# A change to a kernel

A Trainium2 kernel in raw Bass. Each change is traced through the code before it is run; then its result is given, and at the end why.

## The inputs

From the reference program:

~~~python
D_MODEL = 1024
BATCH = 1
SEQ = 256
DEPTH = 2
N_HEADS = 8
N_KV_HEADS = 2
HEAD_DIM = 64
Q_PER_KV = N_HEADS // N_KV_HEADS
ATTN_WIDTH = N_HEADS * HEAD_DIM
KV_WIDTH = N_KV_HEADS * HEAD_DIM
N_BRANCH = 3
CMP_LEN = 32
CMP_STRIDE = 16
CMP_HIDDEN = 128
SEL_LEN = 64
SEL_TOPK = 16
N_LOCAL_SEL = 2
WINDOW = 512
Q_BLOCK = 64
CONV_WIDTH = D_MODEL // 2
CONV_KERNEL = 31
MIX_WIDTH = ATTN_WIDTH + CONV_WIDTH
IN_WIDTH = ATTN_WIDTH + 6 * KV_WIDTH + N_HEADS * N_BRANCH + 2 * CONV_WIDTH
ROPE_THETA = 500000.0
ROPE_DIM = HEAD_DIM // 4
D_FF = 7 * D_MODEL // 2
N_EXPERTS = 8
TOP_K = 2
MOE_BLOCK = 128
EPS = 1e-6
MEM_LEN = 256
MLA_HEADS = 6
MLA_NOPE = 64
MLA_ROPE = 32
MLA_V = 64
MLA_Q_RANK = 256
MLA_KV_RANK = 128
ROPE_THETA_2 = 10000.0
DIFF_HEADS = 6
DIFF_HD = 32
MOBA_HEADS = 4
MOBA_HD = 64
MOBA_BLOCK = 256
MOBA_TOPK = 3
MOBA_Q_CHUNK = 32
Q_BLOCK_2 = 128
CROSS_HEADS = 4
CROSS_HD = D_MODEL // CROSS_HEADS
D_FF_2 = 4 * D_MODEL
NEG = -1e30
N_ALIBI = DIFF_HEADS + MOBA_HEADS
def setup_inputs(seed=0):
    out = dict(first_inputs(seed))
    for name, value in second_inputs(seed + 1).items():
        if name != "x":
            out[name + "_2"] = value
    return out
def setup_inputs(seed=0):
    import zlib
    import numpy as np
    out = dict(_drawn_inputs(seed))
    spreads = {}
    factors = {'q_norm_g': 4.873,
     'k_norm_g': 3.84,
     'cmp_pos_k': 6.464,
     'attn_norm_2': 4.487,
     'mla_q_norm_2': 8.0,
     'mla_kv_norm_2': 8.0,
     'diff_lambda_q1_2': 5.278,
     'diff_lambda_k1_2': 8.0,
     'diff_sub_norm_2': 7.083,
     'cross_norm_2': 8.0,
     'mem_norm_2': 8.0,
     'mlp_norm_2': 2.89,
     'final_norm_2': 2.845}
    for name, (base, spread) in spreads.items():
        noise = np.random.default_rng([zlib.crc32(name.encode()), seed]).standard_normal(out[name].shape)
        drawn = base * np.exp(spread * noise) if base else spread * noise
        out[name] = jnp.asarray(drawn.astype(out[name].dtype))
    for name, factor in factors.items():
        out[name] = (out[name] * factor).astype(out[name].dtype)
    return out
~~~

## The kernel

This version passes the check below. Parts that the changes do not touch are left out, as marked.

~~~python
from contextlib import ExitStack
import numpy as np
import concourse.bass as bass
from concourse import mybir
F32 = mybir.dt.float32
F32R = mybir.dt.float32r
I32 = mybir.dt.int32
U32 = mybir.dt.uint32
ALU = mybir.AluOpType
ACT = mybir.ActivationFunctionType
AX = mybir.AxisListType.X
P = 128
S = 256
T = S // P
D = 1024
KC = D // P
LAYERS = 2
EPS = 1e-6
MASKED = -1e30
BANK = 512
HEADS, KV_HEADS, HD = 8, 2, 64
QPK = HEADS // KV_HEADS
ATTN_W = HEADS * HD
CMP_LEN, CMP_STRIDE, CMP_HID = 32, 16, 128
NCMP = (S - CMP_LEN) // CMP_STRIDE + 1
# ... lines 26 to 32 stand in the diff
F1 = 3584
J1 = F1 // 512
EXPERTS = 8
SLOTS = P
MLA_H, NOPE, MROPE, MLA_V, QRANK, KVR = 6, 64, 32, 64, 256, 128
DIFF_H, DIFF_D = 6, 32
MOBA_H = 4
CROSS_H, CROSS_D = 4, 256
CKV0, KR0, DQ0, DK0, DV0, MQ0, MK0, MV0 = 256, 384, 416, 800, 1184, 1568, 1824, 2080
IN2 = 2336
J2 = 4096 // 512
SLOPES = [2.0 ** (-8.0 * (h + 1) / (DIFF_H + MOBA_H)) for h in range(DIFF_H + MOBA_H)]
RING = 7
SPLITS = 3
AHEAD = SPLITS - 1
PRIMED = 2
BY_HALF = ((0, 0), (0, 1), (1, 0), (1, 1))
BY_TILE = ((0, 0), (1, 0), (0, 1), (1, 1))
PIECE = 2048
HALF = KC // 2
MOE_PIECES = 6 * J1
MOE_HALVES = 4 * J1
C1 = dict(attn=0, ffn=8, cb=16, lng=20, lnb=24, cw=28)
C1W = 28 + CC * TAPS
C2 = dict(attn=0, cross=8, mem=16, mlp=24, qn=32, kvn=34)
C2W = 35
B1W = 4 * HD
B2W = HD + 4 * DIFF_D
class Count:
    def __init__(self):
        self.raw = self.split = self.piece = self.half = self.lin = self.turn = self.mix = 0
        self.norm = self.seen = self.rs = self.pow = self.unit = self.pt = self.hid = self.down = self.ffn = self.misc = 0
def build(nc, a, out):
    ctx = ExitStack()
    with ctx:
        def sb(name, shape, dt=F32):
            return ctx.enter_context(nc.sbuf_tensor(name, shape, dt))
        def sem(name):
            return ctx.enter_context(nc.semaphore(name))
        PS = ctx.enter_context(nc.psum_tensor("PS", [P, 8, BANK], F32))
        ring = sb("ring", [P, RING, PIECE])
        Wh = sb("Wh", [P, SPLITS, PIECE], F32R)
        Wl = sb("Wl", [P, SPLITS, PIECE], F32R)
        X = sb("X", [P, T, D])
        H = sb("H", [P, T, D])
        HTh = sb("HTh", [P, KC, S], F32R)
        HTl = sb("HTl", [P, KC, S], F32R)
        proj = sb("proj", [P, T, IN2])
        scr_at = nc.sbuf_base
        scr = sb("scr", [P, 6656])
        def over_scr(name, first, shape):
            return nc.alloc_sbuf_tensor_at(name, shape, F32R, offset=scr_at + 4 * first)
        SM = sb("SM", [P, 2, 4, S])
        PT = sb("PT", [P, 2, 2, 4, P])
        ident = sb("ident", [P, P])
        ones = sb("ones", [P, P])
        mean_w = sb("mean_w", [P, P])
        before = sb("before", [P, P])
        slot_no = sb("slot_no", [P, P])
        causal = sb("causal", [P, S])
        cmask = sb("cmask", [P, T, 16])
        cvalid = sb("cvalid", [P, T])
        dist = sb("dist", [P, T, S])
        mhalf = sb("mhalf", [P, 1])
        cols = sb("cols", [P, 2 * C1W + 2 * C2W + EXPERTS * KC])
        bc = sb("bc", [P, 2 * B1W + 2 * B2W])
        cpos = sb("cpos", [HD, LAYERS, 2, CMP_LEN])
        cw2 = sb("cw2", [P, LAYERS, 2, HD])
        rw_hi = sb("rw_hi", [P, KC, EXPERTS], F32R)
        rw_lo = sb("rw_lo", [P, KC, EXPERTS], F32R)
        posi = sb("posi", [P, 8], I32)
        posf = sb("posf", [P, 8])
        rowi = sb("rowi", [P, S], I32)
        inv = sb("inv", [P, 24])
        ang = sb("ang", [P, 56])
        red = sb("red", [P, 2, 56])
        trig = sb("trig", [P, 2, 56])
        st = sb("st", [P, 48])
        sumsq = sb("sumsq", [P, 2, T])
        diag = sb("diag", [P, T, P])
        mean_sq = sb("mean_sq", [P, 2, T])
        row_rs = sb("row_rs", [P, 2, T])
        rs = sb("rs", [P, 48])
        rt = sb("rt", [P, 4, 192])
        mx = sb("mx", [P, 2, 4])
        nb = sb("nb", [P, 2, 4])
        sums = sb("sums", [P, 4, 4])
        coef = sb("coef", [P, 2, 4])
        otmp = sb("otmp", [P, 4 * HD])
        norm_tmp = sb("norm_tmp", [P, 384])
        hid = sb("hid", [P, 2, 30])
        kc_sb = sb("kc_sb", [16, 4, HD])
        kcT = sb("kcT", [P, 16])
        lam = sb("lam", [P, LAYERS, 2])
        lam4 = sb("lam4", [P, LAYERS, 4])
        nit = sb("nit", [P, 2], I32)
        rt8 = sb("rt8", [P, 16, 16])
        idx8 = sb("idx8", [P, T, 8], U32)
        rk = sb("rk", [P, T, 17])
        gate = sb("gate", [P, T, 17])
        taps_h = H[:].rearrange("p t d -> p (t d)").rearrange("p (j s) -> p j s", s=P)
        taps_s = SM[:].rearrange("p a b s -> p (a b s)").rearrange("p (j s) -> p j s", s=P)
        def tap_matrix(j):
            return taps_h[:, j, :] if j < T * KC else taps_s[:, j - T * KC + 4, :]
        hid_rows_sb = otmp[0:2 * NCMP, :].rearrange("p (v h) -> p v h", v=2)
        QT = scr[:, 0:24 * S].rearrange("p (m s) -> p m s", s=S)
        CT = scr[:, 4096:4096 + CC * (S + TAPS - 1)].rearrange("p (c s) -> p c s", c=CC)
        Y = scr[:, 5248:5248 + CC * S].rearrange("p (c s) -> p c s", c=CC)
        SQ = scr[:, 4096:4096 + CC * S].rearrange("p (c s) -> p c s", c=CC)
        kblk = PT[:].rearrange("p a b c d -> p (a b c d)")[:, 0:CMP_LEN * 30].rearrange(
            "p (v l n) -> p v l n", v=2, l=CMP_LEN // 2)
        CQT = QT[:, 12:15, :]
        KN = H[:, :, 0:MLA_H * NOPE].rearrange("p t (h d) -> p t h d", d=NOPE)
        QN = proj[:, :, 0:MLA_H * NOPE].rearrange("p t (h d) -> p t h d", d=NOPE)
        VV = scr[:, 22 * S:25 * S].rearrange("p (t h d) -> p t h d", t=T, h=MLA_H)
        QR = scr[:, 18 * S:21 * S].rearrange("p (t h d) -> p t h d", t=T, h=2 * MLA_H)
        KR4 = H[:, :, 768:896].rearrange("p t (n d) -> p t n d", n=4)
        MEM = scr[:, 0:T * D].rearrange("p (t d) -> p t d", t=T)
        CQ = MEM
        CQT8 = scr[:, 2048:4096].rearrange("p (k s) -> p k s", s=S)
        CKT8 = scr[:, 4096:6144].rearrange("p (k s) -> p k s", s=S)
        projf = proj[:].rearrange("p t n -> p (t n)")
        sil = projf[:, 0:1024].rearrange("p (t n) -> p t n", t=T)
        hm = projf[:, 1024:2048].rearrange("p (t n) -> p t n", t=T)
        hTh = over_scr("hTh", 1024, [P, 2, 4, S])
        hTl = over_scr("hTl", 3072, [P, 2, 4, S])
        yeh = over_scr("yeh", 0, [P, 1024])
        yel = over_scr("yel", 4608, [P, 1024])
        xgh = over_scr("xgh", 1024, [P, KC, P])
        xgl = over_scr("xgl", 2048, [P, KC, P])
        hmh = over_scr("hmh", 3072, [P, 4, P])
        hml = over_scr("hml", 3584, [P, 4, P])
        disp = scr[:, 4096:4352].rearrange("p (t s) -> p t s", t=T)
        dispT = over_scr("dispT", 4352, [P, T, P])
        const_ld = sem("const_ld")
        cols_ld = sem("cols_ld")
        x_ld = sem("x_ld")
        const_ok = sem("const_ok")
        w_ld = [sem(f"w_ld{s}") for s in range(RING)]
        w_hi = sem("w_hi")
        w_lo = sem("w_lo")
        w_half = sem("w_half")
        lin_full = sem("lin_full")
        lin_out = sem("lin_out")
        turned = sem("turned")
        turn_out = sem("turn_out")
        pow_in = sem("pow_in")
        pow_out = sem("pow_out")
        rs_in = sem("rs_in")
        rs_out = sem("rs_out")
        x_add = sem("x_add")
        norm_tr = sem("norm_tr")
        norm_hi = sem("norm_hi")
        norm_T = sem("norm_T")
        mix_hi = sem("mix_hi")
        sc_full = sem("sc_full")
        sm_ready = sem("sm_ready")
        p_ready = sem("p_ready")
        pt_full = sem("pt_full")
        pt_out = sem("pt_out")
        o_full = sem("o_full")
        o_out = sem("o_out")
        hid_full = sem("hid_full")
        hid_act = sem("hid_act")
        hid_rows = sem("hid_rows")
        hid_tr = sem("hid_tr")
        hid_hi = sem("hid_hi")
        hid_T = sem("hid_T")
        down_done = sem("down_done")
# ... lines 202 to 207 stand in the diff
        ln_diag = sem("ln_diag")
        mixT_hi = sem("mixT_hi")
        mixT_ok = sem("mixT_ok")
        lam_in = sem("lam_in")
        lam_ok = sem("lam_ok")
        trig_in = sem("trig_in")
        trig_ok = sem("trig_ok")
        mem_ld = sem("mem_ld")
        fin_ld = sem("fin_ld")
        x_done = sem("x_done")
        gate_in = sem("gate_in")
        gate_ok = sem("gate_ok")
        routed = sem("routed")
        router_a = sem("router_a")
        e_ld = [sem(f"e_ld{s}") for s in range(RING)]
        e_hi = sem("e_hi")
        e_lo = sem("e_lo")
        e_half = sem("e_half")
        e_disp = sem("e_disp")
        e_gath = sem("e_gath")
        e_xh = sem("e_xh")
        e_xg = sem("e_xg")
        e_dt = sem("e_dt")
        e_dts = sem("e_dts")
        e_gu = sem("e_gu")
        e_act = sem("e_act")
        e_rows = sem("e_rows")
        e_tr = sem("e_tr")
        e_th = sem("e_th")
        e_T = sem("e_T")
        e_down = sem("e_down")
        e_y = sem("e_y")
        e_yl = sem("e_yl")
        e_comb = sem("e_comb")
        e_acc = sem("e_acc")
        dve_seq = sem("dve_seq")
        pool_seq = sem("pool_seq")
        out_st = sem("out_st")
        def col1(layer, name, n=1, off=0):
            c = layer * C1W + C1[name] + off
            return cols[:, c:c + n]
        def col2(layer, name, n=1, off=0):
            c = 2 * C1W + layer * C2W + C2[name] + off
            return cols[:, c:c + n]
        router_w = cols[:, 2 * (C1W + C2W):].rearrange("p (k e) -> p k e", e=EXPERTS)
        def raw_slot(r, k, n, rows=P):
            return ring[0:rows, r % RING, 0:k * n].rearrange("p (k n) -> p k n", k=k)
        def split_slot(i, k, n):
            return [w[:, i % SPLITS, 0:k * n].rearrange("p (k n) -> p k n", k=k) for w in (Wh, Wl)]
        def bc4(ap, n):
            return ap.unsqueeze(2).to_broadcast([ap.shape[0], ap.shape[1], n])
# ... lines 259 to 278 left out
        def nsa_units():
            out_ = []
            for br in (1, 2, 0):
                for j in range(2):
                    for t in range(T):
# ... lines 284 to 290 left out
                        else:
# ... lines 292 to 295 left out
                            bias = ("shared", causal[:, S - kl:])
# ... lines 297 to 300 left out
        def mla_units():
            out_ = []
            for b0, n in ((0, 2), (2, 1)):
                for t in range(T):
# ... lines 305 to 313 left out
                    out_.append(unit(t, kl, sc, ("shared", causal[:, S - kl:]), 96 ** -0.5, val, MLA_V, ("plain",), dst,
# ... lines 315 to 347 left out
        def cross_units():
            out_ = []
            for g in range(2):
                for t in range(T):
# ... lines 352 to 355 left out
                    out_.append(unit(t, S, sc, None, CROSS_D ** -0.5, val, CROSS_D, ("plain",), dst))
            return out_
        def heads_batch(src, base, width, n_heads, dst0, dst=None):
            out_ = []
            for h in range(0, n_heads, 2):
                k = min(2, n_heads - h)
                srcs = [src[:, t, base + (h + i) * width:base + (h + i + 1) * width]
# ... lines 363 to 367 left out
        for c in range(0, CC, 2):
            t_conv.append(([proj[:, t, GLU_A0 + (c + i) * P:GLU_A0 + (c + i + 1) * P]
                            for i in range(2) for t in range(T)],
                           CT[:, c:c + 2, TAPS - 1:TAPS - 1 + S], None))
# ... lines 372 to 383 left out
        def plain_chunk(src, c0, n=P):
            return [src[:, t, c0:c0 + n] for t in range(T)]
# ... lines 386 to 393 left out
        qn, kn = ([plain_chunk(src, P * b) for b in range(3)] for src in (proj, H))
# ... lines 395 to 469 left out
        def _(sp):
# ... lines 471 to 473 left out
            def load(src, k, n, rows=P):
# ... lines 475 to 477 left out
                sp.dma_start(raw_slot(r, k, n, rows), src).then_inc(w_ld[r % RING], 16)
            def rows_of(w, k0, k, c0, n):
                return w[k0:k0 + k * P, c0:c0 + n].rearrange("(k p) n -> p k n", p=P)
            def split(src, k, n):
                load(src, k, n)
# ... lines 483 to 488 left out
            def plain(src, k, n, outs, rows=P):
                load(src, k, n, rows)
# ... lines 491 to 508 left out
            sp.dma_start(rowi[:], a["positions_2"].to_broadcast([P, S])).then_inc(const_ld, 16)
# ... lines 510 to 575 left out
                sp.dma_start(MEM, a["mem_2"].rearrange("b (t p) d -> p (b t) d", p=P)).then_inc(mem_ld, 16)
                c.unit += 16
                for name, blocks in (("cross_wkv_2", 4), ("cross_wq_2", 2), ("cross_wo_2", 2)):
                    for n in range(blocks):
                        lin_block(a[name][layer], n * 512, 512)
                ffn([a["mlp_w1_2"][layer]], a["mlp_w2_2"][layer], J2)
            sp.wait_ge(o_full, 24 + c.unit)
            sp.dma_start(MEM[:, 0, :], a["final_norm_2"].to_broadcast([P, D])).then_inc(fin_ld, 16)
            for t in range(T):
                sp.wait_ge(x_done, t + 1)
                sp.dma_start(out[0, tok(t), :], H[:, t, :]).then_inc(out_st, 16)
            sp.wait_ge(out_st, 16 * T)
        @block.gpsimd
        def _(pool):
            c = Count()
            def power(*widths):
                for n in widths:
                    c.pow += 1
                    pool.wait_ge(pow_in, c.pow)
                    pool.tensor_tensor(rs[:, 0:n], st[:, 0:n], mhalf[:].to_broadcast([P, n]),
                                       ALU.pow).then_inc(pow_out, 1)
            def row_power(*slots):
                for slot in slots:
                    c.rs += 1
                    pool.wait_ge(rs_in, c.rs)
                    pool.tensor_tensor(row_rs[:, slot, :], mean_sq[:, slot, :], mhalf[:].to_broadcast([P, T]),
                                       ALU.pow).then_inc(rs_out, 1)
            n = 0
            for tile, v in ((ident, 0.0), (ones, 1.0), (mean_w, 1.0 / CONV_CH), (before, 1.0),
                            (causal, 0.0), (cmask, 0.0), (cvalid, 1.0), (mhalf, -0.5), (st, 1.0), (ang, 0.0),
                            (posf, 0.0), (kc_sb, 0.0)):
                pool.memset(tile[:], v).then_inc(pool_seq, 1)
                n += 1
            half1 = np.float32(500000.0) ** (-2.0 * np.arange(8, dtype=np.float32) / np.float32(16))
            half2 = np.float32(10000.0) ** (-np.arange(16, dtype=np.float32) / np.float32(16))
            for i, v in enumerate(list(half1) + list(half2)):
                pool.memset(inv[:, i:i + 1], float(np.float32(v))).then_inc(pool_seq, 1)
                n += 1
            pool.wait_ge(pool_seq, n)
            pool.affine_select(out=ident[:], in_=ident[:], compare_op=ALU.not_equal, fill=1.0, base=0,
                               pattern=[[-1, P]], channel_multiplier=1).then_inc(const_ok, 1)
            pool.affine_select(out=before[:], in_=before[:], compare_op=ALU.is_gt, fill=0.0, base=0,
                               pattern=[[1, P]], channel_multiplier=-1).then_inc(const_ok, 1)
            pool.affine_select(out=causal[:, P:S], in_=causal[:, P:S], compare_op=ALU.is_ge, fill=MASKED,
                               base=0, pattern=[[-1, P]], channel_multiplier=1).then_inc(const_ok, 1)
            for t in range(T):
                pool.affine_select(out=cmask[:, t, :], in_=cmask[:, t, :], compare_op=ALU.is_ge, fill=MASKED,
                                   base=t * P - (CMP_LEN - 1), pattern=[[-CMP_STRIDE, 16]],
                                   channel_multiplier=1).then_inc(const_ok, 1)
            pool.affine_select(out=cvalid[:, 0:1], in_=cvalid[:, 0:1], compare_op=ALU.is_ge, fill=0.0,
# ... lines 626 to 631 stand in the diff
                if layer == 0:
                    pool.wait_ge(const_ld, 16 * 5)
                pool.wait_ge(turn_out, turn_base + 2 + 2)
                for v in range(2):
                    for g in range(2):
                        for h in range(2):
                            for r in range(2):
                                rows_ = slice(64 * r, 64 * r + HD)
                                src = QT[0:HD, 6 + 2 * v + g, 16 * h:16 * h + 240].rearrange(
                                    "p (n b) -> p b n", b=16)[:, r::2, :]
                                pe_ = cpos[:, layer, v, 16 * h + r:16 * h + 16:2]
                                ins = pool.tensor_tensor(kblk[rows_, v, 8 * h:8 * h + 8, g * NCMP:(g + 1) * NCMP], src,
                                                         bc4(pe_, NCMP), ALU.add)
# ... lines 645 to 651 stand in the diff
                power(4, 12)
                row_power(1, 0, 0)
            row_power(0)
        CONST_OK = 7
        @block.tensor
        def _(pe):
            c = Count()
            turned_at = {}
            def piece():
                c.piece += 1
                c.raw += 1
                pe.wait_ge(w_lo, c.piece)
                return c.piece - 1
            def plain(k, n, rows=P):
                pe.wait_ge(w_ld[c.raw % RING], 16 * (c.raw // RING + 1))
                c.raw += 1
                return raw_slot(c.raw - 1, k, n, rows)
            def product(out_, hi, lo, w, wcol, start, stop):
                high, low = (part[wcol] for part in w)
                pe.matmul(out_, hi, high, start=start, stop=False)
                pe.matmul(out_, hi, low, start=False, stop=False)
                return pe.matmul(out_, lo, high, start=False, stop=stop)
            def lin_bank():
                if c.lin >= 4:
                    pe.wait_ge(lin_out, c.lin - 3)
                c.lin += 1
                return 4 + (c.lin - 1) % 4
            def linear(n, late=None, mid=None, after_tile=None):
                banks = [lin_bank() for _ in range(T)]
                for half in range(2):
                    if half == 1 and late:
                        late()
                    w = split_slot(piece(), HALF, n)
                    for t in range(T):
                        normed(half, t)
                        for i in range(HALF):
                            kc = half * HALF + i
                            mm = product(PS[:, banks[t], 0:n], HTh[:, kc, tok(t)], HTl[:, kc, tok(t)], w,
                                         (slice(None), i), kc == 0, kc == KC - 1)
                        if half == 1:
                            mm.then_inc(lin_full, 1)
                        if (half, t) == (0, 0) and after_tile:
                            after_tile()
                    if half == 0:
                        mm.then_inc(w_half, 1)
                        if mid:
                            mid()
            def linear_by_tile(n, between):
                banks = [lin_bank() for _ in range(T)]
                w = [None, None]
                for t in range(T):
# ... lines 703 to 736 left out
            def turn_in(src, half, t):
                for i in range(HALF):
                    kc = half * HALF + i
                    mm = pe.transpose(PS[:, 2 * t + half, i * P:i * P + P], src[:, t, kc * P:kc * P + P], ident[:])
# ... lines 741 to 748 left out
            def turn_half(src, half):
                for t in range(T):
                    turn_in(src, half, t)
# ... lines 752 to 763 left out
            def attention(units, extras={}):
# ... lines 765 to 768 left out
                def scores(i):
# ... lines 770 to 778 left out
                    for pair in zip(range(half), range(half, 2 * half)) if at[half] == 2 else [(m,) for m in range(len(at))]:
                        for k in range(len(un["scores"][0])):
                            for m in pair:
                                q, key = un["scores"][m][k]
                                mm = pe.matmul(PS[:, 2 * (u % 2) + at[m] // 2, (at[m] % 2) * S:(at[m] % 2) * S + un["kl"]],
# ... lines 784 to 999 left out
                    combine(k)
                pe.wait_ge(e_acc, steps * 4 + 4)
            pe.wait_ge(const_ok, CONST_OK)
            pe.wait_ge(x_ld, 16)
            for half in range(2):
                turn_half(X, half)
            for layer in range(LAYERS):
                if layer == 0:
                    linear(IN1_BLOCKS[0][1])
                else:
                    linear_by_tile(IN1_BLOCKS[0][1], last_tile)
                for c0, n in IN1_BLOCKS[1:3]:
                    linear(n)
                rows()
                turn(t_conv)
                for c0, n in IN1_BLOCKS[3:]:
                    linear(n)
                pe.wait_ge(lin_out, c.lin)
                turn(t_cmp)
                bank = lin_bank()
                pe.wait_ge(taps_ready, 4 * (layer + 1))
                for j in range(PE_TAPS):
                    mm = pe.matmul(PS[:, bank, 0:S], tap_matrix(j), CT[:, CC - 1, j:j + S], start=(j == 0),
                                   stop=(j == PE_TAPS - 1))
                mm.then_inc(lin_full, 1)
                rows()
                turn(t_nsa)
                begin, finish = attention(nsa_units(), nsa_extras)
                begin()
                for v in range(2):
                    bank = lin_bank()
                    pe.wait_ge(blk_ready, layer + 1)
                    w = plain(CMP_STRIDE, CMP_HID)
                    for l in range(CMP_STRIDE):
                        mm = pe.matmul(PS[0:2 * NCMP, bank, 0:CMP_HID], kblk[:, v, l, :], w[:, l, :],
                                       start=(l == 0), stop=(l == CMP_STRIDE - 1))
                    mm.then_inc(lin_full, 1)
                bank = lin_bank()
                pe.wait_ge(lin_out, c.lin - 1)
                for v in range(2):
                    mm = pe.transpose(PS[:, bank, 256 + 30 * v:286 + 30 * v], t_hid[v], ident[0:2 * NCMP, 0:2 * NCMP])
                mm.then_inc(turned, 1)
                c.turn += 1
                if layer == 0:
                    pe.wait_ge(const_ld, 16 * 5)
                pe.wait_ge(turn_out, c.turn)
                for v in range(2):
                    for g in range(2):
                        mm = pe.matmul(PS[0:NCMP, bank, (2 * v + g) * HD:(2 * v + g + 1) * HD],
                                       hid[:, v, g * NCMP:(g + 1) * NCMP], cw2[:, layer, v, :], start=True, stop=True)
                mm.then_inc(lin_full, 1)
# ... lines 1051 to 1056 stand in the diff
                turn(t_mix1)
                bank = lin_bank()
                pe.wait_ge(ln_sq, layer + 1)
                for t in range(T):
                    for k in range(CC):
                        mm = pe.matmul(PS[:, bank, t:t + 1], SQ[:, k, tok(t)], mean_w[:, 0:1], start=(k == 0),
                                       stop=(k == CC - 1))
                mm.then_inc(lin_full, 1)
                bank = lin_bank()
                pe.wait_ge(ln_diag, layer + 1)
                mm = pe.matmul(PS[:, bank, 0:S], ones[:], diag[:].rearrange("p t s -> p (t s)"), start=True, stop=True)
                mm.then_inc(lin_full, 1)
                pe.wait_ge(turn_out, c.turn)
                linear(512, lambda: pe.wait_ge(mixT_ok, layer + 1))
                x0 = c.lin
                linear(512, mid=lambda: (added(x0), turn_half(X, 0)))
                if layer == 0:
                    ffn(J1, True, lambda: (added(x0 + 2), turn_half(X, 1)), True)
                else:
                    added(x0 + 2)
                    turn_half(X, 1)
                    moe()
            for layer in range(LAYERS):
                base = c.lin
                if layer == 0:
                    for half in range(2):
                        turn_half(X, half)
                    linear(IN2_BLOCKS[0][1])
                else:
                    linear_by_tile(IN2_BLOCKS[0][1], last_tile)
                linear(IN2_BLOCKS[1][1])
                rows()
                turn(t_latent(layer))
                linear(IN2_BLOCKS[2][1])
                pe.wait_ge(turn_out, c.turn)
                linear_plain(lambda kc, t: CQT[:, kc, tok(t)], 2, 576, 288)
                linear(IN2_BLOCKS[3][1])
                linear_plain(lambda kc, t: CQT[:, 2, tok(t)], 1, 768, 384)
                pe.wait_ge(lin_out, base + 6)
                turn(t_diff)
                begin, finish = attention(diff_units(layer) + moba_units() + mla_units(), mix_extras)
                linear(IN2_BLOCKS[4][1], mid=begin)
                rows()
                finish()
                rows()
                turn(t_mix2)
                pe.wait_ge(turn_out, c.turn)
                linear(512)
                linear(512, mid=lambda: (pe.wait_ge(mem_ld, 16 * (layer + 1)), turn_half(MEM, 0)))
                x0 = c.lin
                linear(512, after_tile=lambda: turn_half(MEM, 1))
# ... lines 1108 to 1123 left out
        def _(act):
# ... lines 1125 to 1170 left out
            def turn(batches):
                for srcs, dst, gain in batches:
# ... lines 1173 to 1175 left out
                    src = PS[0:width, c.turn % 4, 0:n].rearrange("p (m s) -> p m s", m=dst.shape[1])
                    if gain is None:
                        act.activation(dst, src, ACT.Copy).then_inc(turn_out, 1)
                    else:
                        act.activation(dst, src, ACT.Copy, scale=gain).then_inc(turn_out, 1)
# ... lines 1181 to 1328 left out
            for layer in range(LAYERS):
                if layer == 0:
                    act.wait_ge(cols_ld, 16)
                    norm(col1(layer, "attn", 8), BY_HALF[0:2])
                    ahead()
                    norm(col1(layer, "attn", 8), BY_HALF[2:4])
                for k, (c0, n) in enumerate(IN1_BLOCKS):
# ... lines 1336 to 1361 left out
                    if k < 4:
                        for j in range(k * PE_TAPS // 4, (k + 1) * PE_TAPS // 4):
                            ins = act.activation(tap_matrix(j), ident[:], ACT.Copy,
                                                 scale=col1(layer, "cw", 1, (CC - 1) * TAPS + j))
# ... lines 1366 to 1369 left out
                act.activation(Y[:, CC - 1, :], PS[:, 4 + (c.lin - 1) % 4, 0:S], ACT.Identity,
                               bias=col1(layer, "cb", 1, CC - 1)).then_inc(lin_out, 1)
# ... lines 1372 to 1382 left out
                for k in range(CC):
                    for dst in (HTh[:, CC + k, :], Y[:, k, :]):
                        ins = act.activation(dst, Y[:, k, :], ACT.Silu, bias=col1(layer, "lnb", 1, k),
                                             scale=col1(layer, "lng", 1, k))
# ... lines 1387 to 1390 left out
                add_out(col1(layer, "ffn", 8))
                if layer == 0:
                    ffn(J1, True, col1(1, "attn", 8))
                else:
                    row_scale()
                    moe(col1(layer, "ffn", 8))
                    past_moe[0] = True
            for layer in range(LAYERS):
# ... lines 1399 to 1405 left out
                def take_heads(parts, width):
                    for half in range(2):
                        for t in range(T):
                            c.lin += 1
                            act.wait_ge(lin_full, c.lin)
                            src = PS[:, 4 + (c.lin - 1) % 4, 0:3 * width].rearrange("p (h d) -> p h d", h=3)
                            o = 0
                            for dst in parts:
                                d = dst.shape[-1]
                                ins = act.activation(dst[:, t, 3 * half:3 * half + 3, :], src[:, :, o:o + d], ACT.Copy)
# ... lines 1416 to 1472 left out
        def _(dve):
# ... lines 1474 to 1480 left out
            def power():
                c.pow += 1
                dve.wait_ge(pow_out, c.pow)
# ... lines 1484 to 1492 left out
            def low_scaled(dst, src, hi, gains, width):
                for k in range(HALF):
                    ins = dve.scalar_tensor_tensor(out=dst[:, k, :], in0=src[:, k * width:(k + 1) * width],
# ... lines 1496 to 1505 left out
            def mean_eps(n, width, meanwhile=None):
# ... lines 1507 to 1509 left out
                power()
            def eps_in(n, width):
                dve.tensor_scalar(st[:, 0:n], st[:, 0:n], 1.0 / width, EPS, ALU.mult, ALU.add).then_inc(pow_in, 1)
            def square(src, t, n):
                part = slice(n * 512, n * 512 + 512)
                return dve.tensor_tensor_reduce(H[:, t, part], src[:, t, part], src[:, t, part], 1.0, 0.0, ALU.mult,
                                                ALU.add, sumsq[:, n, t:t + 1])
            def row_power(slot):
                seq(dve.tensor_tensor(mean_sq[:, slot, :], sumsq[:, 0, :], sumsq[:, 1, :], ALU.add))
                dve.tensor_scalar(mean_sq[:, slot, :], mean_sq[:, slot, :], 1.0 / D, EPS, ALU.mult,
                                  ALU.add).then_inc(rs_in, 1)
# ... lines 1521 to 1534 left out
            def add_out(gains):
                c.piece += 2
                ahead()
                for n in range(2):
                    for t in range(T):
                        bank = bank_of()
                        row = X[:, t, n * 512:n * 512 + 512]
                        dve.tensor_tensor(row, PS[:, bank, :], row, ALU.add).then_inc(lin_out, 1)
# ... lines 1543 to 1550 left out
            def heads_norm(src, s0, n, width, gain, rs0):
                seq(dve.tensor_tensor(src, src, bc4(rs[:, rs0:rs0 + n][0:src.shape[0]], width), ALU.mult))
                seq(dve.tensor_tensor(src, src, gain.unsqueeze(1).to_broadcast([src.shape[0], n, width]), ALU.mult))
            def rotate(x1, x2, cos, sin, n, half, signal=None):
                p = x1.shape[0]
                r = [rt[0:p, i, 0:n * half].rearrange("p (n h) -> p n h", n=n) for i in range(4)]
                cb = cos.unsqueeze(1).to_broadcast([p, n, half])
                sb_ = sin.unsqueeze(1).to_broadcast([p, n, half])
                dve.tensor_tensor(r[0], x1, cb, ALU.mult)
                dve.tensor_tensor(r[1], x2, sb_, ALU.mult)
                dve.tensor_tensor(r[2], x2, cb, ALU.mult)
                seq(dve.tensor_tensor(r[3], x1, sb_, ALU.mult))
                dve.tensor_tensor(x1, r[0], r[1], ALU.subtract)
                last = dve.tensor_tensor(x2, r[2], r[3], ALU.add)
# ... lines 1565 to 1568 left out
            def rotate_apart(q, cos, sin):
                r = [rt[:, i, 0:MLA_H * 16].rearrange("p (n h) -> p n h", n=MLA_H) for i in range(4)]
                x1, x2 = q[:, 0:MLA_H, 0:16], q[:, 0:MLA_H, 16:32]
                cb, sb_ = (v.unsqueeze(1).to_broadcast([P, MLA_H, 16]) for v in (cos, sin))
                dve.tensor_tensor(r[0], x1, cb, ALU.mult)
                dve.tensor_tensor(r[1], x2, sb_, ALU.mult)
                dve.tensor_tensor(r[2], x2, cb, ALU.mult)
                seq(dve.tensor_tensor(r[3], x1, sb_, ALU.mult))
                for k, op in ((0, ALU.subtract), (1, ALU.add)):
# ... lines 1578 to 1581 left out
            def rotate_copies(k, copies, cos, sin, signal=None):
# ... lines 1583 to 1588 left out
                for i, op in ((0, ALU.subtract), (1, ALU.add)):
# ... lines 1590 to 1595 left out
            def conv_ops(layer, k0, k1):
                for k in range(k0, k1):
                    j, ch = CONV_OPS[k]
                    src = CT[:, ch, j:j + S]
                    w = col1(layer, "cw", 1, ch * TAPS + j)
                    if j == 0:
                        dve.tensor_scalar(Y[:, ch, :], src, w, col1(layer, "cb", 1, ch), ALU.mult,
                                          ALU.add).then_inc(conv_step, 1)
                        continue
                    if (j, ch) != (PE_TAPS, CC - 1):
                        dve.wait_ge(conv_step, layer * len(CONV_OPS) + CONV_OPS.index((j - 1, ch)) + 1)
                    dve.scalar_tensor_tensor(out=Y[:, ch, :], in0=src, scalar=w, in1=Y[:, ch, :],
                                             op0=ALU.mult, op1=ALU.add).then_inc(conv_step, 1)
            def attention(units, extras={}, between=None):
# ... lines 1610 to 1612 left out
                def mask(i):
# ... lines 1614 to 1618 left out
                    raw = PS[:, 2 * (u % 2):2 * (u % 2) + 2, :].rearrange("p b (m s) -> p (b m) s", s=S)[:, un["slots"], 0:kl]
# ... lines 1620 to 1622 left out
                    elif un["bias"][0] == "shared":
                        for m in range(n):
                            ins = dve.tensor_tensor_reduce(tile[:, m, :], raw[:, m, :], un["bias"][1], 1.0, -3e38,
                                                           ALU.add, ALU.max, mx[:, u % 2, m:m + 1])
                        seq(ins)
                    else:
                        for m, s in enumerate(un["bias"][2]):
                            ins = dve.scalar_tensor_tensor(out=tile[:, m, :], in0=un["bias"][1], scalar=s,
                                                           in1=raw[:, m, :], op0=ALU.mult, op1=ALU.add)
# ... lines 1632 to 1636 left out
                def end(i):
# ... lines 1638 to 1650 left out
                    elif kind[0] == "diff":
                        seq(dve.tensor_tensor(cf, cf, lam4[:, kind[1], :], ALU.mult))
                        seq(dve.tensor_tensor(tmp, o, bc4(cf, dv), ALU.mult))
                        dve.tensor_tensor(dst, tmp[:, 0:2, :], tmp[:, 2:4, :], ALU.add).then_inc(o_out, 1)
                    else:
# ... lines 1656 to 1666 left out
                        else:
                            seq(dve.tensor_tensor(tmp, o, bc4(cf, dv), ALU.mult))
                            dve.tensor_tensor(dst, dst, tmp.rearrange("p (a b) d -> p a b d", a=2),
                                              ALU.add).then_inc(o_out, 1)
# ... lines 1671 to 1678 left out
            def ffn(chunks, gated, gains=None):
# ... lines 1680 to 1709 left out
                for t in range(T):
# ... lines 1711 to 1714 left out
                    for half in range(2):
                        row = X[:, t, half * 512:half * 512 + 512]
                        dve.tensor_tensor(row, PS[:, down_bank(t, half, c.lin), :], row, ALU.add).then_inc(x_add, 1)
# ... lines 1718 to 1729 left out
            def moe(layer):
# ... lines 1731 to 1761 left out
                dve.tensor_tensor(rt8[:, 0:2, 0:8], rt8[:, 9:11, 0:8], rt8[:, 11:13, 0:8], ALU.add).then_inc(router_a, 1)
                dve.tensor_tensor(rt8[:, 7, 0:T], top[:, :, 1], top[:, :, 0], ALU.subtract).then_inc(gate_in, 1)
                dve.wait_ge(gate_ok, 1)
                seq(dve.tensor_scalar(rt8[:, 13, 0:T], rt8[:, 8, 0:T], 1.0, None, ALU.add))
# ... lines 1766 to 1770 left out
                for t in range(T):
                    ins = dve.scalar_tensor_tensor(out=gate[:, t, 1:9], in0=rt8[:, 11 + t, 0:8],
                                                   scalar=rt8[:, 14, t:t + 1], in1=gate[:, t, 1:9],
                                                   op0=ALU.mult, op1=ALU.add)
# ... lines 1775 to 1777 left out
                seq(dve.scalar_tensor_tensor(out=rk[:, :, 0:8], in0=rt8[:, 0:2, 0:8], scalar=-1000.0,
                                             in1=PS[:, bank, 0:16].rearrange("p (t e) -> p t e", t=T),
                                             op0=ALU.mult, op1=ALU.add))
                dve.tensor_reduce(rt8[:, 15, 0:1], PS[:, bank, 16:24], AX, ALU.max).then_inc(lin_out, 1)
                dve.wait_ge(lin_out, c.lin)
                seq(dve.tensor_scalar(rk[:, :, 8:16], rk[:, :, 0:8], 1000.0 - SLOTS, None, ALU.add))
                seq(dve.tensor_scalar(rk[:, :, 0:8], rk[:, :, 0:8], 1000.0, None, ALU.add))
                seq(dve.tensor_scalar(rt8[:, 15, 1:2], rt8[:, 15, 0:1], float(SLOTS), 8.0, ALU.is_gt, ALU.mult))
                dve.tensor_scalar(nit[:, 1:2], rt8[:, 15, 1:2], 7.0, None, ALU.add)
                dve.tensor_scalar(nit[:, 0:1], rt8[:, 15, 1:2], 8.0, None, ALU.add).then_inc(routed, 1)
                dve.wait_ge(routed, 1)
                last = dve.value_load(nit[0:1, 1:2], min_val=EXPERTS - 1, max_val=2 * EXPERTS - 1)
                gains = col1(layer, "ffn", 8)
# ... lines 1791 to 1805 left out
                def accumulate(k, i):
# ... lines 1807 to 1809 left out
                    dve.scalar_tensor_tensor(out=row, in0=PS[:, 6 + k % 2, :], scalar=gate[:, t, bass.ds(i, 1)],
                                             in1=row, op0=ALU.mult, op1=ALU.add).then_inc(e_acc, 1)
# ... lines 1812 to 1864 left out
            def angles():
# ... lines 1866 to 1879 left out
                for k in range(2):
                    seq(dve.tensor_scalar(turns[:, k, :], ang[:], phase[k], 1.0 / two_pi, ALU.add, ALU.mult))
                seq(dve.tensor_scalar(turns, turns, magic, None, ALU.add))
                seq(dve.tensor_scalar(turns, turns, magic, None, ALU.subtract))
                seq(dve.tensor_copy(red[:], ang[:].unsqueeze(1).to_broadcast([P, 2, 56])))
                for part in (p1, p2, p3):
                    seq(dve.scalar_tensor_tensor(out=red[:], in0=turns, scalar=-part, in1=red[:], op0=ALU.mult,
                                                 op1=ALU.add))
                seq(dve.tensor_scalar(red[:, 1, :], red[:, 1, :], phase[1], None, ALU.add))
# ... lines 1889 to 1896 left out
                seq(dve.tensor_tensor(dist[:, 0, 0:P], dist[:, 0, 0:P], causal[:, P:S], ALU.subtract))
# ... lines 1898 to 1900 left out
            def lambdas():
                for layer in range(LAYERS):
                    l0 = 2 * B1W + layer * B2W + HD
                    for k in range(2):
                        lq, lk = (bc[:, l0 + (2 * k + i) * DIFF_D:l0 + (2 * k + i + 1) * DIFF_D] for i in range(2))
                        ins = dve.tensor_tensor_reduce(rt[:, 2 * layer + k, 0:DIFF_D], lq, lk, 1.0, 0.0, ALU.mult,
                                                       ALU.add, lam[:, layer, k:k + 1])
# ... lines 1908 to 1911 left out
                for layer in range(LAYERS):
                    for k in (2, 3):
                        ins = dve.tensor_scalar(lam4[:, layer, k:k + 1], lam[:, layer, 0:1], -lambda_start(layer), None,
                                                ALU.add)
# ... lines 1916 to 1920 left out
            for layer in range(LAYERS):
                if layer == 0:
                    norm(col1(layer, "attn", 8), BY_HALF[0:2])
                    ahead()
                    norm(col1(layer, "attn", 8), BY_HALF[2:4])
# ... lines 1926 to 1933 left out
                seq(dve.memset(CT[:, :, 0:TAPS - 1], 0.0))
# ... lines 1935 to 1944 left out
                taps = len(CONV_OPS)
# ... lines 1946 to 1961 left out
                for t in range(T):
                    for c0, n, gi in regions:
# ... lines 1964 to 1966 left out
                        seq(dve.tensor_reduce(st[:, o:o + n], sq.rearrange("p (h d) -> p h d", d=HD), AX, ALU.add))
# ... lines 1968 to 1981 left out
                def between(i, n):
                    if i == 1:
# ... lines 1984 to 1986 left out
                        seq(dve.tensor_reduce(st[0:NCMP, 0:2], sq, AX, ALU.add))
                        eps_in(2, HD)
                    elif i == 3:
                        power()
# ... lines 1991 to 1998 left out
                mean = PS[:, bank, 0:S].unsqueeze(1).to_broadcast([P, CC, S])
                dve.tensor_tensor(Y, Y, mean, ALU.subtract).then_inc(lin_out, 1)
                dve.wait_ge(lin_out, c.lin)
                dve.tensor_tensor(SQ, Y, Y, ALU.mult).then_inc(ln_sq, 1)
                turn_mix(t_mix1_lo, t_mix1)
                bank = bank_of()
                dve.tensor_scalar(st[:, 0:T], PS[:, bank, 0:T], EPS, None, ALU.add).then_inc(pow_in, 1)
                power()
# ... lines 2007 to 2010 left out
                dve.tensor_tensor(Y, Y, PS[:, bank, 0:S].unsqueeze(1).to_broadcast([P, CC, S]),
                                  ALU.mult).then_inc(lin_out, 1)
                ahead()
                for k in range(CC):
                    dve.wait_ge(mixT_hi, layer * CC + k + 1)
                    ins = dve.tensor_tensor(HTl[:, CC + k, :], Y[:, k, :], HTh[:, CC + k, :].bitcast(F32), ALU.subtract)
                ins.then_inc(mixT_ok, 1)
                add_out(col1(layer, "ffn", 8))
                if layer == 0:
                    ffn(J1, True, col1(1, "attn", 8))
# ... lines 2021 to 2025 left out
            for layer in range(LAYERS):
# ... lines 2027 to 2043 left out
                for t, c0, n, o in parts:
                    view = proj[:, t, c0:c0 + n]
                    seq(dve.tensor_tensor_reduce(junk[:, 0:n], view, view, 1.0 / n, 0.0, ALU.mult, ALU.add,
# ... lines 2047 to 2062 left out
                def between(i, n):
# ... lines 2064 to 2066 left out
                    elif i == 8:
                        for t in range(T):
                            view = H[:, t, 384:768]
                            seq(dve.tensor_tensor(norm_tmp[:], view, view, ALU.mult))
                            seq(dve.tensor_reduce(st[:, 6 * t:6 * t + 6],
                                                  norm_tmp[:].rearrange("p (h d) -> p h d", d=64), AX, ALU.add))
                        eps_in(12, 64)
                    elif i == 10:
                        power()
# ... lines 2076 to 2118 left out
def kernel(**inputs):
# ... lines 2120 to 2125 left out
    for l in range(LAYERS):
        cols += [by_partition(x[k][l]) for k in ("attn_norm_g", "ffn_norm_g", "conv_b", "conv_ln_g", "conv_ln_b")]
        cols.append(x["conv_w"][l].reshape(TAPS, CC, P).transpose(2, 1, 0).reshape(P, CC * TAPS))
# ... lines 2129 to 2150 left out
    out = nc.dram_tensor("out_0", (1, S, D), F32, kind="ExternalOutput").ap()
# ... lines 2152 to 2154 left out
~~~

## The check

Each version is built for the chip and then run in the instruction-level simulator with its race detector on. The run must end, and the outputs must be finite and agree with the reference within bounds. A version can fail by a data race, a semaphore race, a deadlock, NaN or inf, wrong values, a read of memory that it has not written, or a refusal by the build. The simulator fills memory that was never written with NaN and refuses most reads of bytes that still belong to an earlier tile.

## Change 1, to the kernel above

~~~diff
--- before.py
+++ after.py
@@ -26,7 +26,8 @@
 CONV_CH, TAPS = 512, 31
 CC = CONV_CH // P
 PE_TAPS = 28
-CONV_OPS = [(j, ch) for j in range(TAPS) for ch in range(CC - 1)] + [(j, CC - 1) for j in range(PE_TAPS, TAPS)]
+POOL_CH = CC - 2
+CONV_OPS = [(j, ch) for j in range(TAPS) for ch in range(POOL_CH)] + [(j, CC - 1) for j in range(PE_TAPS, TAPS)]
 Q0, KCMP0, VCMP0, KSLC0, VSLC0, KWIN0, VWIN0, GATE0, GLU_A0, GLU_G0 = (
     0, 512, 640, 768, 896, 1024, 1152, 1280, 1304, 1816)
 IN1 = 2328
@@ -202,6 +203,7 @@
         down_first = sem("down_first")
         rows_ready = sem("rows_ready")
         conv_step = sem("conv_step")
+        pool_step = sem("pool_step")
         taps_ready = sem("taps_ready")
         blk_ready = sem("blk_ready")
         ln_sq = sem("ln_sq")
@@ -626,6 +628,17 @@
                                base=-(CMP_LEN - 1), pattern=[[0, 1]], channel_multiplier=1).then_inc(const_ok, 1)
             pool.iota(slot_no[:], pattern=[[1, P]], base=0, channel_multiplier=0,
                       allow_small_or_imprecise_dtypes=True).then_inc(const_ok, 1)
+            def conv_taps(layer, j0, j1):
+                acc = Y[:, POOL_CH, :]
+                for j in range(j0, j1):
+                    src, w = CT[:, POOL_CH, j:j + S], col1(layer, "cw", 1, POOL_CH * TAPS + j)
+                    if j == 0:
+                        pool.tensor_scalar(acc, src, w, col1(layer, "cb", 1, POOL_CH), ALU.mult,
+                                           ALU.add).then_inc(pool_step, 1)
+                    else:
+                        pool.wait_ge(pool_step, layer * TAPS + j)
+                        pool.scalar_tensor_tensor(out=acc, in0=src, scalar=w, in1=acc, op0=ALU.mult,
+                                                  op1=ALU.add).then_inc(pool_step, 1)
             turn_base = 0
             for layer in range(LAYERS):
                 row_power(0)
@@ -645,7 +658,11 @@
                 ins.then_inc(blk_ready, 1)
                 pool.wait_ge(blk_ready, layer + 1)
                 turn_base += 2 + 2 + 1 + 3 + 2
-                power(24, 2, T)
+                power(24)
+                conv_taps(layer, 0, 12)
+                power(2)
+                conv_taps(layer, 12, TAPS)
+                power(T)
                 row_power(0)
             for layer in range(LAYERS):
                 row_power(0)
@@ -1051,6 +1068,7 @@
                 finish(rows)
                 bank = lin_bank()
                 pe.wait_ge(conv_step, (layer + 1) * len(CONV_OPS))
+                pe.wait_ge(pool_step, (layer + 1) * TAPS)
                 for k in range(CC):
                     mm = pe.matmul(PS[:, bank, 0:S], mean_w[:], Y[:, k, :], start=(k == 0), stop=(k == CC - 1))
                 mm.then_inc(lin_full, 1)
~~~

### Trace

1. The hunks in order.
   - Constants: `POOL_CH = CC - 2` is 2, since `CC` is 512/128 = 4. `CONV_OPS` becomes 31 × 2 + 3 = 65 entries, where it held 31 × 3 + 3 = 96.
   - Semaphores: `pool_step` is added.
   - Pool function: `conv_taps` reads `CT[:, 2, ...]` and two kinds of columns in `cols`, and writes `Y[:, 2, :]`.
   - Layer loop on Pool: `power(24, 2, T)` is split, with taps 0..11 after the first call and taps 12..30 after the second.
   - PE: a second wait, `pool_step` at `(layer + 1) * TAPS`, precedes the mean matmul.

2. Coverage of channels. The vector engine keeps channels 0 and 1 for all taps, plus (28,3), (29,3) and (30,3). PE forms taps 0..27 of channel 3, and ACT evacuates them into `Y[:, CC - 1, :]` with the bias. Pool does channel 2, taps 0..30. No tap is lost or doubled. Tap 0 on Pool takes weight offset 62 + 0 and bias offset 2, matching the vector form `ch * TAPS + j` and `col1(layer, "cb", 1, ch)`. Tap 30 takes offset 92 and reads columns 30..285 of a row 286 wide, so it is in bounds.

3. Vector counts after the shortening. For (1,0), `CONV_OPS.index((0, 0)) + 1` is 1. For (15,1), the predecessor (14,1) has index 29, so the wait is 30 in layer 0. For (30,3), the predecessor is index 63, so the wait is 64. Layer 1 adds 65. PE waits for 65, then 130. Are the slices passed to `conv_ops` still complete? `taps = len(CONV_OPS)` follows the new length, but the calls are left out, as is the wait that puts (28,3) after ACT's write. Nothing printed holds the old 96.

4. The chain on Pool. Layer 0, j = 0 has no wait and increments to 1; j = 1 waits for 1; j = 12 waits for 12, after `power(2)`; j = 30 waits for 30 and increments to 31. Layer 1, j = 1 waits for 32, reached only after its own j = 0; the last increment makes 62. PE waits for 31, then 62. Each wait needs every increment issued before it, so no different set can meet it. The explicit wait also orders the read of `acc` after the preceding write, which Pool queue order would not by itself establish across cores; here each lane also stays on its own partition.

5. Is the body of CT written before Pool reads it? `pool.wait_ge(turn_out, turn_base + 2 + 2)` stands before the block build. `t_conv` has two batches (channels 0–1 and 2–3) and `t_cmp` follows, with `turn(t_conv)` before `turn(t_cmp)` on PE. So 4 covers both CT batches, and ACT attaches the increment to the activation that writes `dst`. In layer 1 the base is 10, giving 14. That wait closes the body.

6. The left pad, columns 0..29, comes from another engine: `seq(dve.memset(CT[:, :, 0:TAPS - 1], 0.0))`. Tap 0 reads those columns. Whether ACT's `turn_out` implies the memset is not traced here. However, `power(24)` waits for `pow_in` first. The vector engine raises that after the reductions over `regions`, and those follow the memset in its program. A further `seq` stands between, so its completion is ordered if `seq` waits as its use throughout implies; its body is left out. Placing the taps after `power(24)` closes the pad.

7. The weights and bias sit in `cols`. ACT executes `act.wait_ge(cols_ld, 16)` before its first norm, and the `turn_out` increments Pool waited on come later in ACT's program. The load is thus ordered before Pool's reads through ACT.

8. Overlaps in `scr`. CT occupies floats 4096..5239, its channel 2 at 4668..4953. Y channel 2 is 5760..6015. `SQ` spans 4096..5119 and does cover CT channel 2. Could the vector engine write SQ during Pool's taps? It first does `dve.tensor_tensor(Y, Y, mean, ALU.subtract)` on the mean bank, whose `lin_full` follows PE's `pool_step` wait, so all 31 taps have completed. The same line guards the subtraction in Y. `QT` reaches 6143 nominally, but the indices printed for this phase, `6 + 2 * v + g`, are at most 9. The `t_nsa` destinations are left out.

9. Layer 1 reuse. Pool's tap 0 overwrites Y channel 2, last touched by ACT's `Silu` and the vector read for `HTl` in layer 0. Pool passes a layer 1 `turn_out` wait and a layer 1 `pow_in` first, both later in those engines' programs. The layer 0 PE reads precede the `lin_full` that released the subtraction. The next pad memset and CT turns follow PE's layer 0 `pool_step` wait. `hTl` ends at 5120 and belongs to the earlier FFN, so no late access remains there.

10. Can the split `power` deadlock? Taps 0..11 wait only on Pool's own completions. `power(2)` needs `eps_in(2, HD)` from unit i == 1; the vector engine blocks at i == 3 until `pow_out`, which Pool gives after 12 taps and its own wait. Then 19 taps run without outside waits, while PE is held at 31. `power(T)` needs the variance formed after that PE wait, and Pool reaches it only after tap 30. The order 24, 2, T is unchanged, so `pow_out` counts still match.

11. Operand legality. Every new Pool operand is fp32 in SBUF; none is in PSUM. All start at partition 0 with unit free steps, and both pointer scalars in tap 0 are fp32. Is `scalar_tensor_tensor` accepted on Pool? The Trainium skill's GPSIMD page lists elementwise work as possible but slower and does not mention this form, so a refusal cannot be excluded. Bias, multiply and add keep the vector order, leaving no value change beyond rounding.

12. Weighing: no certain fault follows from the printed lines. The riskiest new access is tap 0's read of the zeroed pad, closed by `power(24)` standing before `conv_taps(layer, 0, 12)`; the reuse of CT as SQ is closed by `pe.wait_ge(pool_step, (layer + 1) * TAPS)`. The residual risks are the build's acceptance of the fused form on Pool and the unseen `conv_ops` slices. The forecast is a pass.

Verdict before the run: it passes the check (chance of passing: 68 in 100).

### Result

The version was refused by the build.

~~~text
ValueError: I-1044: Engine Pool is invalid for TensorScalarPtr instruction. Must be DVE. A scalar_tensor_tensor runs only on the Vector engine (DVE), and the compiler refuses the program. Use nc.vector.scalar_tensor_tensor
  line 2170, in kernel: build(nc, aps, out)
  line 590, in build: @block.gpsimd
  line 662, in _: conv_taps(layer, 0, 12)
  line 640, in conv_taps: pool.scalar_tensor_tensor(out=acc, in0=src, scalar=w, in1=acc, op0=ALU.mult,
~~~

## Trying a fix

Step 11 named this risk: the build refuses `scalar_tensor_tensor` on Pool, reached at line 640 from line 662, `conv_taps(layer, 0, 12)`. The repair can multiply with `tensor_scalar` and add with `tensor_tensor`, both ordered by semaphore; `diag` can hold the product, because its printed uses follow PE's `pool_step` wait in each layer.

~~~diff
--- before.py
+++ after.py
@@ -631,4 +631,6 @@
             def conv_taps(layer, j0, j1):
                 acc = Y[:, POOL_CH, :]
+                prod = diag[:].rearrange("p t s -> p (t s)")
+                first = layer * (2 * TAPS - 1)
                 for j in range(j0, j1):
                     src, w = CT[:, POOL_CH, j:j + S], col1(layer, "cw", 1, POOL_CH * TAPS + j)
@@ -637,7 +639,8 @@
                                            ALU.add).then_inc(pool_step, 1)
                     else:
-                        pool.wait_ge(pool_step, layer * TAPS + j)
-                        pool.scalar_tensor_tensor(out=acc, in0=src, scalar=w, in1=acc, op0=ALU.mult,
-                                                  op1=ALU.add).then_inc(pool_step, 1)
+                        pool.wait_ge(pool_step, first + 2 * j - 1)
+                        pool.tensor_scalar(prod, src, w, None, ALU.mult).then_inc(pool_step, 1)
+                        pool.wait_ge(pool_step, first + 2 * j)
+                        pool.tensor_tensor(acc, prod, acc, ALU.add).then_inc(pool_step, 1)
             turn_base = 0
             for layer in range(LAYERS):
@@ -1069,5 +1072,5 @@
                 bank = lin_bank()
                 pe.wait_ge(conv_step, (layer + 1) * len(CONV_OPS))
-                pe.wait_ge(pool_step, (layer + 1) * TAPS)
+                pe.wait_ge(pool_step, (layer + 1) * (2 * TAPS - 1))
                 for k in range(CC):
                     mm = pe.matmul(PS[:, bank, 0:S], mean_w[:], Y[:, k, :], start=(k == 0), stop=(k == CC - 1))
~~~

The build stopped after tap 0's `tensor_scalar`, so the call of that form is accepted, and `tensor_tensor` already runs on Pool. Each layer now counts 1 + 30 × 2 = 61, and PE waits for 61 and 122. `diag` holds exactly 256 floats and costs no space; its normalisation write follows the last `power(T)`. A left-out use of `diag` and the unseen `conv_ops` slices remain the risks, with a pass more likely. Chance of passing: 77 in 100.

The patched version passed the check.

The run confirms that the build takes `tensor_scalar` with a `None` second scalar, and `tensor_tensor`, on Pool, and that 61 and 122 match the increments; the patched version was not run on a chip. It cures the fault and keeps channel 2 on Pool, with one more instruction for each later tap. That `diag` is free meanwhile partly rests on left-out lines, its write among them; the run met no conflict.

## Why change 1 failed

The rule that decides the case is the build's: `scalar_tensor_tensor` has a Vector engine form alone, whatever its operands, counts or order. Before the change the channel's taps were issued from `dve`, where that form is legal, and this protected them. Tap 0 raised no refusal because it takes the `tensor_scalar` branch.

On a chip. The build refuses this version, so no program exists and nothing reaches a chip.

The trace in hindsight. Step 11 stopped short. It asked whether `scalar_tensor_tensor` is accepted on Pool and answered that "a refusal cannot be excluded", but it did not look for the form among the printed Pool calls. Step 12 then counted it as a residual risk and forecast a pass; that forecast was false.

The printed code gave a warning. Every other visible `scalar_tensor_tensor` is a `dve` call, while Pool's compute calls printed before the change are `tensor_tensor`, `memset`, `affine_select` and `iota`. That pattern alone is no proof, since `tensor_scalar` had no precedent there either and was accepted, but it marked the call as the one to question.

The counts of steps 3, 4 and 5 hold for the version they trace: 65 entries in `CONV_OPS`, PE waits of 31 and 62 on `pool_step`, and 4 then 14 on `turn_out`. That version stopped at the build, so its order was never run. The patched version keeps the placement of the taps between the `power` calls, and it passed with its own counts.

To carry over. When a change moves work from the Vector engine to Pool, check each instruction form against what Pool accepts before tracing order: `scalar_tensor_tensor` is refused there, while `tensor_scalar` followed by `tensor_tensor`, on fp32 operands in SBUF as here, is accepted.
